# A change to a kernel

A Trainium2 kernel in raw Bass. Each change is traced through the code before it is run; then its result is given, and at the end why.

## The inputs

From the reference program:

~~~python
D_MODEL = 1024
BATCH = 1
SEQ = 1024
DEPTH = 2
HEAD_DIM = 64
ROPE_THETA = 500000.0
ROT_DIM = HEAD_DIM // 4
GRID_W = 64
EPS = 1e-6
NEG_INF = -1e30
QBLK = 128
A_HEADS = 3 * D_MODEL // (4 * HEAD_DIM)
A_WIDTH = A_HEADS * HEAD_DIM
A_PATTERNS = ((128, 1), (512, 4), (2048, 16))
B_GROUP_DIM = 64
B_GROUPS = D_MODEL // (4 * B_GROUP_DIM)
B_WIDTH = B_GROUPS * B_GROUP_DIM
B_CHUNK = 128
EVEN_IN = 3 * A_WIDTH + 2 * B_WIDTH
C_HEADS = D_MODEL // (2 * HEAD_DIM)
C_Q_RANK = D_MODEL // 4
C_KV_RANK = D_MODEL // 8
C_NOPE = HEAD_DIM
C_ROPE = HEAD_DIM // 2
C_V = HEAD_DIM
D_HEADS = D_MODEL // (2 * HEAD_DIM)
D_KV_HEADS = 2
D_GROUP = D_HEADS // D_KV_HEADS
D_THETA = 10000.0
ODD_IN = C_Q_RANK + C_KV_RANK + C_ROPE + (D_HEADS + 2 * D_KV_HEADS) * HEAD_DIM
N_EXPERTS = 16
EC_FACTOR = 2
EXPERT_FF = 512
DEPTH_2 = 1
CTX_LEN = 256
ATTN_WIDTH = D_MODEL // 2
N_Q_HEADS = ATTN_WIDTH // HEAD_DIM
N_KV_HEADS = N_Q_HEADS // 4
Q_PER_KV = N_Q_HEADS // N_KV_HEADS
WINDOW = 128
def setup_inputs(seed=0):
    out = dict(first_inputs(seed))
    for name, value in second_inputs(seed + 1).items():
        if name != "x":
            out[name + "_2"] = value
    return out
def setup_inputs(seed=0):
    import zlib
    import numpy as np
    out = dict(_drawn_inputs(seed))
    spreads = {}
    factors = {'norm_mix': 3.118,
     'even_gmlp_norm': 4.011,
     'even_b_spatial': 4.119,
     'odd_cq_norm': 8.0,
     'odd_ckv_norm': 8.0,
     'odd_dq_norm': 8.0,
     'odd_dk_norm': 8.0,
     'final_norm': 2.789,
     'ctx_2': 4.941,
     'norm1_g_2': 3.662,
     'sink_2': 8.0,
     'decay_w0_2': 3.373,
     'decay_w2_2': 3.79,
     'k_k_2': 64.0,
     'lnx_w_2': 64.0,
     'lnx_b_2': 200.0,
     'norm2_g_2': 8.0}
    for name, (base, spread) in spreads.items():
        noise = np.random.default_rng([zlib.crc32(name.encode()), seed]).standard_normal(out[name].shape)
        drawn = base * np.exp(spread * noise) if base else spread * noise
        out[name] = jnp.asarray(drawn.astype(out[name].dtype))
    for name, factor in factors.items():
        out[name] = (out[name] * factor).astype(out[name].dtype)
    return out
~~~

## The kernel

This version passes the check below. Parts that the changes do not touch are left out, as marked.

~~~python
from contextlib import contextmanager
import numpy as np
import concourse.bass as bass
from concourse import mybir
F32 = mybir.dt.float32
F32R = mybir.dt.float32r
U32 = mybir.dt.uint32
BF16 = mybir.dt.bfloat16
ALU = mybir.AluOpType
ACT = mybir.ActivationFunctionType
AX = mybir.AxisListType
P = 128
D = 1024
# ... lines 14 to 36 left out
    def __init__(self, q, pieces, v, bias, out, col=0, width=1024, head=0, fresh=False, stacked=None):
        self.q, self.pieces, self.v, self.bias, self.out = q, pieces, v, bias, out
        self.col, self.width, self.head, self.fresh, self.stacked = col, width, head, fresh, stacked
# ... lines 40 to 60 left out
    def at(self, name, kb, shape, dt=F32):
        self.n += 1
        nbytes = int(np.prod(shape[1:])) * (2 if dt == BF16 else 4)
        assert ARENA + kb * KB + nbytes <= 229344, (name, kb, shape)
        return self.nc.alloc_sbuf_tensor_at(f"{name}_{self.n}", shape, dt, offset=ARENA + int(kb * KB))
# ... lines 66 to 74 left out
def norm_rows(c, src, dst, tiles, gain, scr, source=None, result=None, columns=None):
# ... lines 76 to 123 left out
def transposes(c, groups, loads=()):
    nc, ps = c.nc, c.psum
    n = len(groups)
    with stage(nc, "block_transposed", "act_copied", "dve_copied", "loads_done") as (
# ... lines 128 to 152 left out
        def _(act):
            for i in range(1, n, 2):
                src, dst, scale, shift = copy(i, act)
                if scale is None:
                    act.activation(dst, src, ACT.Copy).then_inc(act_copied, 1)
# ... lines 158 to 177 left out
def cols_in_parts(c, rows, cols, tiles, chunks, turned=None, scale=None, shift=None, loads=(), by_class=()):
    ps = c.psum
    groups = [(h, k) for h in range(0, tiles, 4) for k in range(chunks)]
    with stage(c.nc, "block_transposed", "act_value_ready", "dve_value_ready", "high_ready", "low_ready",
# ... lines 182 to 209 left out
        def _(act):
            for i in range(len(groups)):
# ... lines 212 to 221 left out
                act.activation(hi, src, ACT.Copy).then_inc(high, 1)
        @block.vector
        def _(dve):
# ... lines 225 to 233 left out
            for i in range(len(groups)):
# ... lines 235 to 237 left out
                dve.tensor_tensor(lo, src, hi.bitcast(F32), ALU.subtract).then_inc(low, 1)
def linear(c, kt, units, weights, ring, evacuate):
    nc, ps = c.nc, c.psum
    on_act, act_evacuate, dve_evacuate = evacuate
    before = {u: sum(1 for v in range(u) if on_act(v) == on_act(u)) for u in range(len(units))}
# ... lines 243 to 279 left out
    def __init__(self, c, src, gain, kb, ring, tiles=TILES, source=None, first=None):
        self.src, self.gain, self.ring, self.source, self.first = src, gain, ring, source, first
# ... lines 282 to 289 left out
    def __init__(self, c, src, kb, rows, cols, gain, columns=None, shift=None, kept=None, loads=()):
        self.src, self.rows, self.ring, self.cols = src, rows, rows.shape[1], cols
# ... lines 292 to 302 left out
def project(c, cols, w_dram, spans, raw_kb, parts_kb, on_act, evacuate, kt=KT, tiles=TILES, rows=None, norm=None,
            scale=None, shift=None, turned=None, loads=(), store=None, tail=None, pool_first=None,
            dve_between=None, group_norms=(), stored_twice=False, dve_first=None):
    ps = c.psum
# ... lines 307 to 312 left out
    width = lambda n: spans[n // hk][1] - spans[n // hk][0]
# ... lines 314 to 353 left out
    with stage(c.nc, "weights_loaded_0", "weights_loaded_1", "high_ready", "low_ready", "unit_summed",
# ... lines 355 to 428 left out
        if pool_first is not None or (tail is not None and tail.parts):
            @block_.gpsimd
            def _(pool):
# ... lines 432 to 434 left out
                if tail is not None and tail.parts:
                    for t in range(tiles):
                        pool.wait_ge(tail_scaled, t + 1)
                        row = tail.rows[:, t % tail.ring]
                        pool.tensor_tensor(row, row, tail.shift[:], ALU.add).then_inc(tail_shifted, 1)
# ... lines 440 to 504 left out
        def _(act):
# ... lines 506 to 535 left out
            def cols_hi(g):
# ... lines 537 to 547 left out
                act.activation(to[0], src, ACT.Copy).then_inc(cols_high, 1)
# ... lines 549 to 619 left out
        def _(dve):
# ... lines 621 to 637 left out
            def split(n):
                for k in range(KP) if n == 0 else [slice(0, KP)]:
                    dve.wait_ge(high, k + 1 if n == 0 else split_at(n))
                    dve.tensor_tensor(part[:, n % 2, 1, k, 0:width(n)], raw[:, n % 2, k, 0:width(n)],
                                      part[:, n % 2, 0, k, 0:width(n)].bitcast(F32), ALU.subtract).then_inc(low, 1)
# ... lines 643 to 650 left out
            def cols_lo(g):
                src, to = place(g)
                dve.wait_ge(cols_high, g + 1)
                dve.tensor_tensor(to[1], src, to[0].bitcast(F32), ALU.subtract).then_inc(cols_low, 1)
            def scale_finished(t):
# ... lines 656 to 659 left out
                to, row, gains = tail.rows[:, t % tail.ring], tail.src[:, t], tail.gain_b[:]
                if tail.columns is not None:
                    to = to.rearrange("p (k q) -> p q k", k=tail.columns)
                    row, gains = (a.rearrange("p (q k) -> p q k", k=tail.columns) for a in (row, gains))
                dve.scalar_tensor_tensor(to, row, tail.st[:, 2, t:t + 1], gains, ALU.mult, ALU.mult)\
                   .then_inc(tail_scaled, 1)
            def copy_turned(t):
                for g in (2 * t, 2 * t + 1) if tail.parts else (2 * t,):
                    to, src = tail.turned_to(g), ps[:, tail.bank(g), :].rearrange("p (a b) -> p a b", b=P)
                    if tail.parts:
                        dve.wait_ge(tail_high, g + 1)
                        dve.tensor_tensor(to[1], src, to[0].bitcast(F32), ALU.subtract).then_inc(tail_low, 1)
# ... lines 672 to 745 left out
def attention(c, works, scale, tiles_kb, extra_kb, width, sink=None, bias=None, loads=()):
    nc, ps = c.nc, c.psum
# ... lines 748 to 763 left out
    with stage(nc, "scores_ready", "scores_taken", "probs_ready", "ring_turned", "act_turned", "dve_turned",
# ... lines 765 to 778 left out
        def _(pe):
# ... lines 780 to 822 left out
            def turn_out(i):
                pe.wait_ge(out_copied, i + 1)
                bank = slot_free(place["out", i])
                pe.transpose(bank[:, 0:P], ot_b[:, i % 2, :], c.ident[:]).then_inc(turned, 1)
# ... lines 827 to 840 left out
        def _(act):
# ... lines 842 to 848 left out
            def copy(i, a):
# ... lines 850 to 854 left out
                act.activation(pt_b[:, a, 0:m, :].rearrange("p a b -> p (a b)"), ps[:, 4 + g % 3, 0:m * P],
                               ACT.Copy).then_inc(act_turned, 1)
            def out_cols(i):
# ... lines 858 to 860 left out
                act.activation(ot_b[:, i % 2, :], ps[:, 7, 0:P], ACT.Copy).then_inc(out_copied, 1)
# ... lines 862 to 920 left out
def dilated_attention(c, qkT, vz, ag, bias, kb, stats_kb, loads, small):
    nc, ps, dram = c.nc, c.psum, c.dram
# ... lines 923 to 956 left out
    with stage(nc, "scores_ready", "scores_taken", "probs_ready", "ring_turned", "act_turned", "dve_turned", "weighted",
# ... lines 958 to 1003 left out
        def _(pe):
# ... lines 1005 to 1027 left out
            def turn(i):
                for u in (0, 1):
                    pe.wait_ge(probs_ready, 4 * i + 2 * u + 2)
                    bank = slot_free(place[i, u])
                    for a in (0, 1):
                        for ch in (0, 1):
                            col = (2 * a + ch) * P
# ... lines 1035 to 1071 left out
        def _(act):
# ... lines 1073 to 1087 left out
            def out_cols(i):
                act.wait_ge(weighted, i + 1)
                if near(i):
                    if i - 2 >= WIDE:
                        act.wait_ge(turned, place["out", i - 2] + 1)
                    act.activation(near_out[i % 2], ps[:, 7, 0:256], ACT.Copy).then_inc(out_copied, 1)
# ... lines 1094 to 1226 left out
    ps = c.psum
# ... lines 1228 to 1249 left out
    def __init__(self, c, x, gain, kb, stats_kb, where=None):
# ... lines 1251 to 1276 left out
class Modulation:
# ... lines 1278 to 1302 left out
        ps = self.c.psum
# ... lines 1304 to 1324 left out
    def on_scalar(self, act):
        for i in range(self.CHUNKS):
# ... lines 1327 to 1329 left out
            act.activation(self.rows[:, i % 2], self.c.psum[:, 4 + i % 2, :], ACT.Copy).then_inc(self.copied, 1)
# ... lines 1331 to 1341 left out
def experts(c, hT, wr, layer, ada_kb):
    nc, dram, ps = c.nc, c.dram, c.psum
# ... lines 1344 to 1387 left out
    with stage(nc, *ada.NAMES, "aff_cleared", "first_loaded", "pick_ready", "quarters_ready",
# ... lines 1389 to 1408 left out
        def _(pe):
# ... lines 1410 to 1429 left out
            pe.transpose(ps[:, 3, 16:32], chosen[:, 1], c.ident[0:16, 0:16]).then_inc(best_turned, 1)
# ... lines 1431 to 1440 left out
        def _(dve):
# ... lines 1442 to 1445 left out
            flat = ps[:, 0, 0:128].rearrange("p (t e) -> p t e", e=16)
# ... lines 1447 to 1449 left out
            dve.tensor_tensor(lg[:], flat, wide(sm[:, 0]), ALU.subtract).then_inc(max_off, 1)
# ... lines 1451 to 1473 left out
    with stage(nc, *[f"picked_{i}" for i in range(PICKS)], "picked_turned", "picked_high", "picked_low", "high_ready", "low_ready",
# ... lines 1475 to 1556 left out
        def _(act):
# ... lines 1558 to 1581 left out
            for n in range(len(pieces) + AHEAD):
                if n == 2:
                    picked_hi(0)
                if n < len(pieces):
# ... lines 1586 to 1589 left out
                    act.activation(part[:, n % PART_SLOTS, 0], raw[:, n % RAW_SLOTS], ACT.Copy).then_inc(high, 1)
                behind(n, gate_up_done, down_done)
        @block.vector
        def _(dve):
# ... lines 1594 to 1601 left out
            def picked_lo(e):
                for h in range(2):
                    dve.wait_ge(picked_high, 2 * e + h + 1)
                    lo, hi = (xT[:, i, 4 * h:4 * h + 4].rearrange("p a b -> p (a b)") for i in (1, 0))
                    dve.tensor_tensor(lo, ps[:, h, :], hi.bitcast(F32), ALU.subtract).then_inc(picked_low, 1)
            def down_done(e):
                if e + 1 < NE:
                    dve.wait_ge(act_high, e + 2)
                    lo, hi = (aT[:, i].rearrange("p a b -> p (a b)") for i in (1, 0))
                    dve.tensor_tensor(lo, ps[:, 4, :], hi.bitcast(F32), ALU.subtract).then_inc(act_low, 1)
            for n in range(len(pieces) + AHEAD):
                if n == 2:
                    picked_lo(0)
                if n < len(pieces):
                    dve.wait_ge(high, n + 1)
                    dve.tensor_tensor(part[:, n % PART_SLOTS, 1], raw[:, n % RAW_SLOTS],
                                      part[:, n % PART_SLOTS, 0].bitcast(F32), ALU.subtract).then_inc(low, 1)
                behind(n, gate_up_done, down_done)
def latent_heads(c, low, wq, wkv, qn, kn, qr, kr, vc):
    nc, ps = c.nc, c.psum
# ... lines 1622 to 1636 left out
    at = {x: u for u, x in enumerate(units)}
    with stage(nc, "summed", "act_copied", "dve_copied", "high_ready", "rotated", "dve_step") as (
# ... lines 1639 to 1692 left out
        def _(act):
            for u, (kind, n, h) in enumerate(units):
                if kind in in_parts:
                    act.wait_ge(summed, u + 1)
                    src, high, _, _, _ = target(u)
                    act.activation(high, src, ACT.Copy).then_inc(high_ready, 1)
                elif by_act(u):
                    act.wait_ge(summed, u + 1)
                    to = lowT[:, n, span(h)] if kind == "turned" else rows[:, n] if kind == "rotated" else vc[:, n]
                    act.activation(to, ps[:, u % 8, 0:256 if kind == "rotated" else 512], ACT.Copy)\
                       .then_inc(act_copied, 1)
        @block.vector
        def _(dve):
            step = Step(dve, dve_step)
            for u, (kind, n, h) in enumerate(units):
                if kind in in_parts:
                    dve.wait_ge(high_ready, high_at(u))
                    _, _, src, high, to = target(u)
                    dve.tensor_tensor(to, src, high.bitcast(F32), ALU.subtract).then_inc(dve_copied, 1)
# ... lines 1712 to 1714 left out
                if kind == "rotated" and n % 4 == 3:
                    dve.wait_ge(act_copied, act_at(u))
                    ts = slice(n - 3, n + 1)
# ... lines 1718 to 1721 left out
def odd_mixer(c, x):
# ... lines 1723 to 1731 left out
    def copy_out(a, b, t, act, p, step):
        if b <= 416:
            act.activation(square[:, t, 0:256], p[:, 0:256], ACT.Square, accum_out=sums[:, 0, 0, t:t + 1])
            act.activation(square[:, t, 256:384], p[:, 256:384], ACT.Square, accum_out=sums[:, 0, 1, t:t + 1])
            return act.activation(low[:, t, a:b], p, ACT.Copy)
        if b <= 928:
            return act.activation(dqk[:, t, a - 416:b - 416], p, ACT.Copy)
        act.activation(dqk[:, t, 512:640], p[:, 0:128], ACT.Copy)
        return act.activation(dv[:, t], p[:, 128:256], ACT.Copy)
# ... lines 1741 to 1746 left out
    q_tmp = [c.at("rope_tmp", kb, [P, TILES, 8, 16]) for kb in (118, 122, 194, 198)]
    k_tmp = [c.at("rope_tmp", 102 + i, [P, TILES, 2, 16]) for i in range(4)]
    def turn_heads(n, dve, step, wait_span):
        for at, h0, h1, tmp in ((3, 0, 8, q_tmp), (5, 8, 10, k_tmp)):
# ... lines 1751 to 1766 left out
    with stage(c.nc, "rooted", "dve_step") as (block, rooted, dve_step):
# ... lines 1768 to 1773 left out
        def _(dve):
# ... lines 1775 to 1780 left out
            for t in range(TILES):
                for kind, cols in ((0, slice(0, 256)), (1, slice(256, 384))):
# ... lines 1783 to 1789 left out
    half = [slice(0, 64), slice(64, 128)]
# ... lines 1791 to 1822 left out
def condition(c):
    nc, dram, ps = c.nc, c.dram, c.psum
# ... lines 1825 to 1828 left out
    flat = lambda a: a.rearrange("(r p) -> r p", p=P)
    rows = [(0, flat(dram["b_ada_2"][0])), (48, flat(dram["c_2"][0])), (56, flat(dram["c_ctx_2"])),
            (64, dram["decay_w0_2"][0].rearrange("a (r p) -> (a r) p", p=P)),
            (72, dram["iclr_a0_2"][0].rearrange("a (r p) -> (a r) p", p=P)),
            (80, flat(dram["k_k_2"][0])), (84, flat(dram["k_a_2"][0])),
            (88, dram["r_k_2"][0].rearrange("(r a) e -> r (a e)", a=2)), (92, flat(dram["norm2_g_2"][0]))]
    with stage(nc, "cleared", "loaded", "turned", "copied") as (block, cleared, loaded, turned, copied):
# ... lines 1836 to 1840 left out
        def _(sp):
# ... lines 1842 to 1844 left out
            for tap in range(3):
                cw = dram["conv_w_2"][0, tap]
                sp.dma_start(vb[14 * tap:14 * tap + 12, :], flat(cw[0:1536])).then_inc(loaded, 16)
# ... lines 1848 to 1850 left out
        def _(pe):
            pe.wait_ge(loaded, 16 * (len(rows) + 9))
            pe.transpose(ps[:, 0, 0:P], va[:], c.ident[:])
            pe.transpose(ps[:, 1, 0:P], vb[:], c.ident[:]).then_inc(turned, 1)
# ... lines 1855 to 1867 left out
def second_block(c, x, xf):
    nc, dram, ps = c.nc, c.dram, c.psum
# ... lines 1870 to 1883 left out
    v = c.at("v_rows", 86, [P, 2 + TILES, 128])
    kx = c.at("ctx_k_rows", 91, [P, 2, 256])
    qk = c.at("qk_rows", 93, [P, TILES, 768])
    def copy_out(a, b, t, act, p, step):
        if b <= 512:
            return act.activation(qk[:, t, a:b], p, ACT.Copy)
        act.activation(qk[:, t, 512:640], p[:, 0:128], ACT.Copy)
        return act.activation(v[:, 2 + t], p[:, 128:256], ACT.Copy)
    def copy_ctx(a, b, t, act, p, step):
        act.activation(kx[:, t, 0:128], p[:, 0:128], ACT.Copy)
        act.activation(kx[:, t, 128:192], p[:, 64:128], ACT.Copy)
        act.activation(kx[:, t, 192:256], p[:, 0:64], ACT.Copy)
        return act.activation(v[:, t], p[:, 128:256], ACT.Copy)
# ... lines 1897 to 1927 left out
    half = [slice(0, 64), slice(64, 128)]
# ... lines 1929 to 1947 left out
    def sigmoid(a, b, t, act, p, step):
        col = (a - 2464) % D
        return act.activation(gate[:, t, col:col + b - a], p, ACT.Sigmoid)
# ... lines 1951 to 1999 left out
def mlp(c, x, h, up_raw, down_raw, w_up, w_down, up, down, hidden, act_tmp, gated, gate):
    nc, dram, ps = c.nc, c.dram, c.psum
    steps = 4 * D // 256
    with stage(nc, "up_loaded_0", "up_loaded_1", "down_loaded_0", "down_loaded_1", "up_high", "up_split",
# ... lines 2004 to 2050 left out
        def _(act):
            def up_hi(s):
# ... lines 2053 to 2056 left out
                act.activation(up[:, 0], up_raw[:, s % 2], ACT.Copy).then_inc(up_high, 1)
            def down_hi(s):
# ... lines 2059 to 2062 left out
                act.activation(down[:, 0], down_raw[:, s % 2], ACT.Copy).then_inc(down_high, 1)
            def square(s, half):
                for i in (2 * half, 2 * half + 1):
# ... lines 2066 to 2075 left out
                    act.activation(hidden[:, 0, i % 2, half * 512:(half + 1) * 512], act_tmp[:, 1, i % 2],
                                   ACT.Copy).then_inc(hidden_high, 1)
# ... lines 2078 to 2090 left out
        def _(dve):
            def up_lo(s):
                dve.wait_ge(up_high, s + 1)
                dve.tensor_tensor(up[:, 1], up_raw[:, s % 2], up[:, 0].bitcast(F32), ALU.subtract)\
                   .then_inc(up_split, 1)
            def down_lo(s):
                dve.wait_ge(down_high, s + 1)
                dve.tensor_tensor(down[:, 1], down_raw[:, s % 2], down[:, 0].bitcast(F32), ALU.subtract)\
                   .then_inc(down_split, 1)
            def hidden_lo(s, half):
                for i in (2 * half, 2 * half + 1):
                    dve.wait_ge(hidden_high, 4 * s + i + 1)
                    cols = slice(half * 512, (half + 1) * 512)
                    dve.tensor_tensor(hidden[:, 1, i % 2, cols], act_tmp[:, 1, i % 2],
                                      hidden[:, 0, i % 2, cols].bitcast(F32), ALU.subtract)\
                       .then_inc(hidden_split, 1)
            def add(s, tiles):
                for i in range(2 * tiles[0], 2 * tiles[-1] + 2):
                    u = 16 * s + i
                    t, cols = i // 2, slice((i % 2) * 512, (i % 2 + 1) * 512)
# ... lines 2111 to 2115 left out
            def add_up(u):
                t, cols = u % 16 // 2, slice((u % 2) * 512, (u % 2 + 1) * 512)
# ... lines 2118 to 2137 left out
def rwkv(c, h, hc, w_in, conv, vT, first_raw):
    nc, dram, ps = c.nc, c.dram, c.psum
# ... lines 2140 to 2150 left out
    vctx, vlat = c.at("v_ctx_rows", 0.75, [P, 2, 512]), c.at("v_rows", 190.5, [P, TILES, 512])
    blocks = c.at("head_blocks", 206.5, [P, P])
    sc = c.at("bonus_rows", 207, [P, TILES, 8])
    ka = c.at("k_a_vectors", 207.25, [P, 2, 4])
    half = c.at("half_biases", 207.28125, [P, 16])
    rks = c.at("r_k_heads", 207.34375, [P, 4, 8])
# ... lines 2157 to 2162 left out
    before = [sum(len(x) for x in units[:p]) for p in range(15)]
    pieces = [(0, 512), (512, 1024), (1024, T_ALL)]
    v_groups = [(0, 2, vctx, 0), (2, 6, vlat, 0), (6, 10, vlat, 4)]
    with stage(nc, "weights_loaded_0", "weights_loaded_1", "high_ready", "low_ready", "edges_cleared", "summed",
# ... lines 2167 to 2182 left out
        def _(pool):
            for col in (0, CTX + 1, T_ALL + 2):
                pool.memset(ub[:, :, col:col + 1], 0.0).then_inc(edges, 1)
        @block.tensor
        def _(pe):
# ... lines 2188 to 2197 left out
            def turn_values(j):
                pe.wait_ge(convolved, V_AT + j + 1)
                pe.wait_ge(key_maxed, 12)
                for q, (t0, t1, _, _) in enumerate(v_groups):
# ... lines 2202 to 2204 left out
                    for t in range(t0, t1):
                        last = pe.transpose(ps[:, 6 + i % 2, (t - t0) * P:(t - t0 + 1) * P],
                                            rw[:, 8 + j, t * P:(t + 1) * P], c.ident[:])
# ... lines 2208 to 2225 left out
        def _(act):
            def split(p):
# ... lines 2228 to 2231 left out
                act.activation(part[:, p % 2, 0, :, 0:n], raw_of(p)[:, :, 0:n], ACT.Copy).then_inc(high, 1)
            split(0)
            for p, j in enumerate(order):
# ... lines 2235 to 2247 left out
                for i, (a, b, o) in enumerate(units[p]):
                    u = before[p] + i
                    act.wait_ge(summed, u + 1)
                    act.activation(ub[0:widths[j], p % 2, o:o + b - a], ps[0:widths[j], u % 6, 0:b - a], ACT.Copy)\
                       .then_inc(copied, 1)
                if 0 <= p - 1 - V_AT < 4:
                    i = p - 1 - V_AT
                    for q, (t0, t1, to, first) in enumerate(v_groups):
                        act.wait_ge(v_turned, 3 * i + q + 1)
                        act.activation(to[:, first:first + t1 - t0, i * P:(i + 1) * P],
                                       ps[:, 6 + (3 * i + q) % 2, 0:(t1 - t0) * P].rearrange("p (t n) -> p t n", n=P),
                                       ACT.Copy).then_inc(v_copied, 1)
# ... lines 2260 to 2263 left out
        def _(dve):
            step = Step(dve, dve_step)
            def split(p):
                n = widths[order[p]]
                dve.wait_ge(high, p + 1)
                dve.tensor_tensor(part[:, p % 2, 1, :, 0:n], raw_of(p)[:, :, 0:n],
                                  part[:, p % 2, 0, :, 0:n].bitcast(F32), ALU.subtract).then_inc(low, 1)
            split(0)
            step(dve.tensor_scalar(ka[:, 0], vT[:, 84:88], 0.5, None, ALU.mult),
                 dve.tensor_scalar(ka[:, 1], vT[:, 84:88], -0.5, 1.0, ALU.mult, ALU.add),
                 dve.tensor_scalar(half[:], vT[:, 64:80], 0.5, None, ALU.mult),
                 dve.memset(rate_bias[:], -DEC / 2), dve.memset(rks[:], 0.0), dve.memset(sc[:], 0.0))
            for n in range(8):
                r = slice(64 * (n % 2), 64 * (n % 2) + 64)
                step(dve.tensor_copy(rks[r, n // 2, n:n + 1], vT[r, 88 + n // 2:89 + n // 2]))
# ... lines 2279 to 2327 left out
    for n in range(4):
        b = Stream()
        b.lw, b.rate, b.F, b.e1, b.e3, b.kd = (c.at(name, 6 + 8 * n + i, [P, 2, P]) for i, name in enumerate((
            "log_decay", "rate", "running_log", "exp_after", "exp_inverse", "key")))
        b.ar = c.at("a_and_r", 12 + 8 * n, [P, 2, 2, P])
        b.bt, b.kt, b.bb, b.kb, b.rk = b.rate, b.e3, b.lw, b.F, b.kd
        H = 74 + 12.5 * n if n < 3 else 38
        b.LL = c.at("pairs", H, [P, 2, 2, 2, 2, 64])
        b.M = c.at("inverse", H + 4, [P, 4, 64])
        b.MT = c.at("inverse_turned", H + 5, [P, 4, 64])
        b.X = c.at("below_diagonal", H + 6, [P, 4, 32])
# ... lines 2339 to 2344 stand in the diff
        b.SG = c.at("state_decayed", H + 12, [P, 2, 64])
        b.ge = c.at("decay_to_end", 55.25 + n / 32, [P, 4])
        streams.append(b)
    tiles = [list(range(NT)), [1, 0] + list(range(NT - 1, 1, -1))]
    v_rows = lambda C, t, cols: vctx[C, t, cols] if t < 2 else vlat[C, t - 2, cols]
    scan(c, loads, tiles, streams, masks, rw, v_rows, y, sc, ka, half, rate_bias, rks, keep, eye, w2, DEC)
    hg = rw[0:96, 13, CTX:]
    sq = c.at("squares", 74, [P, TILES, 8, 64])
    lnw, lnb = c.at("lnx_w_rows", 90, [P, 512]), c.at("lnx_b_rows", 92, [P, 512])
# ... lines 2354 to 2359 left out
    with stage(nc, "variance_ready", "root_ready", "gate_open", "gates_ready", "gated", "gate_weights_loaded",
# ... lines 2361 to 2381 left out
        def _(dve):
# ... lines 2383 to 2386 left out
            step(dve.tensor_tensor(y4, y4, wide(st[:, 2]), ALU.subtract))
# ... lines 2388 to 2391 left out
            step(dve.tensor_tensor(y4, y4, wide(st[:, 2]), ALU.mult),
                 dve.tensor_tensor(sq[:], vlat[:].rearrange("p t (h e) -> p t h e", e=64), wide(sc[:]), ALU.mult))
# ... lines 2394 to 2414 left out
def scan(c, loads, tiles_of, streams, masks, rw, v_rows, y, sc, ka, half, rate_bias, rks, keep, eye, w2, DEC):
    nc, ps = c.nc, c.psum
    kk, r_, k_ = rw[:, 8:12, :], rw[:, 0:4, :], rw[:, 4:8, :]
    tok = lambda t: slice(t * P, (t + 1) * P)
    half_of = lambda par: slice(64 * par, 64 * par + 64)
    flat = lambda a: a[:].rearrange("p a b -> p (a b)")
# ... lines 2421 to 2423 left out
    HEADS = [(par, jj) for par in (0, 1) for jj in (0, 1)]
    slot = lambda par, jj: 2 * par + jj
    CH = [(cc, half_of(cc)) for cc in (0, 1)]
    def first_blocks(a, level, d):
        v = a.rearrange("p (g two n) -> p g two n", two=2, n=2 << level) if len(a.shape) == 2 else \
            a.rearrange("p h (g two n) -> p h g two n", two=2, n=2 << level)
        return v[:, :, d, :] if len(a.shape) == 2 else v[:, :, :, d, :]
    first_half = lambda d: slice(32 * d, 32 * d + 32)
# ... lines 2432 to 2438 stand in the diff
            block, dve_step, lora_loaded, tables_loaded, *sems):
        sem = [dict(zip(names, sems[i * len(names):(i + 1) * len(names)])) for i in range(4)]
        every = [(i // 2, i % 2, streams[i], sem[i], 2 * i) for i in range(4)]
        LAG = PHASES // 4
        @block.sync
        def _(sp):
            for to, source in loads[:4]:
                sp.dma_start(to, source).then_inc(lora_loaded, 16)
# ... lines 2447 to 2450 left out
        def _(pe):
            pe.wait_ge(lora_loaded, 64)
            def stream(d, g, b, s, A):
                B = A + 1
                order = (0, 1) if d == 0 else (1, 0)
                for i, t in enumerate(tiles_of[d]):
                    emit = t >= 2
                    if i >= 1:
                        pe.wait_ge(s["tile_done"], i)
                    for jj in (0, 1):
                        j = 2 * g + jj
                        for kind in (0, 1):
                            rows = slice(32 * kind, 32 * kind + 32)
                            last = pe.matmul(ps[:, A + kind, jj * P:(jj + 1) * P], w2[rows, d, j * P:(j + 1) * P],
# ... lines 2465 to 2469 left out
                    for kind, key in ((0, b.bt), (1, b.kt)):
                        for jj in (0, 1):
                            for cc, C in CH:
                                for par in (0, 1):
                                    o = (2 * kind + jj) * P
                                    last = pe.matmul(ps[C, A + par, o:o + P].rearrange("p (a n) -> p a n", a=2),
                                                     key[half_of(par), jj, C], b.ar[half_of(par), jj, :, C],
                                                     start=True, stop=True)
# ... lines 2478 to 2497 stand in the diff
                        n = 5 * i + level
                        pe.wait_ge(s["m_ready"], n + 1)
                        for par, jj in HEADS:
                            h4 = slot(par, jj)
                            for cc, C in CH:
                                last = pe.matmul(ps[C, A, h4 * 32:(h4 + 1) * 32], b.LL[C, par, 0, jj, 0, :],
                                                 first_blocks(b.M[C, h4], level, d), start=True, stop=True)
                        last.then_inc(s["x_done"], 1)
                        yield
                        if n == 4:
                            pe.wait_ge(s["x_wide_cleared"], 1)
                        if level == 0:
                            pe.wait_ge(s["lkv_copied"], i + 1)
                        pe.wait_ge(s["x_masked"], n + 1)
                        pe.wait_ge(s["mt_ready"], n + i + 1)
                        for h4 in range(4):
                            for cc, C in CH:
                                out = ps[C, B, h4 * 32:(h4 + 1) * 32]
                                if level < 4:
                                    last = pe.matmul(out, b.MT[C, h4], b.X[C, h4], start=True, stop=True)
                                else:
                                    last = pe.matmul(out, b.XW[C, h4], b.MT[C, h4, second_half(d)],
                                                     start=True, stop=True)
                        last.then_inc(s["m_done"], 1)
                        yield
                    pe.wait_ge(s["mt_ready"], 6 * i + 6)
                    if i == 0:
                        pe.wait_ge(s["state_cleared"], 1)
                    for q, cc in enumerate(order):
                        C, n = half_of(cc), 2 * i + q
                        if n:
                            pe.wait_ge(s["state_ready"], n)
                        for jj in (0, 1):
                            for par in (0, 1):
                                last = pe.matmul(ps[C, A + par, jj * 64:(jj + 1) * 64], b.ar[half_of(par), jj, 0, C],
                                                 b.S[half_of(par), n % 3, jj], start=True, stop=True)
                        last.then_inc(s["a_state_done"], 1)
                        yield
                        pe.wait_ge(s["z_ready"], n + 1)
                        for h4 in range(4):
                            last = pe.matmul(ps[C, A + cc, 256 + h4 * 64:256 + (h4 + 1) * 64], b.MT[C, h4], b.Z[C, h4],
# ... lines 2539 to 2542 left out
                        for jj in (0, 1):
                            for par in (0, 1):
                                col, h = (2 * jj + par) * 64, 4 * g + 2 * jj + par
                                out = ps[half_of(par), A + cc, 256 + jj * 64:256 + (jj + 1) * 64]
                                pe.matmul(out, b.tm[C, 0, col:col + 64], b.U[C, slot(par, jj)], start=True, stop=False)
                                last = pe.matmul(out, b.tm[C, 1, col:col + 64], v_rows(C, t, slice(h * 64, h * 64 + 64)),
# ... lines 2549 to 2551 left out
                    if emit:
                        pe.wait_ge(s["state_ready"], 2 * i + 2)
                        for q, cc in enumerate(order):
                            C = half_of(cc)
                            for jj in (0, 1):
                                for par in (0, 1):
                                    last = pe.matmul(ps[C, A + par, 128 + jj * 64:128 + (jj + 1) * 64],
                                                     b.ar[half_of(par), jj, 1, C],
                                                     b.S[half_of(par), (2 * i + q) % 3, jj],
                                                     start=(jj == 0), stop=False)
                        last.then_inc(s["y_started"], 1)
                    yield
                    if emit:
                        pe.wait_ge(s["y_started"], sum(1 for x in tiles_of[d][:i + 1] if x >= 2))
                        for jj in (0, 1):
                            for par in (0, 1):
                                h = 4 * g + 2 * jj + par
                                for cc, C in CH:
# ... lines 2570 to 2580 stand in the diff
        @block.scalar
        def _(act):
            def stream(d, g, b, s, A):
                B = A + 1
                for i, t in enumerate(tiles_of[d]):
                    act.wait_ge(s["lora_done"], i + 1)
                    for kind, dst in ((0, b.lw), (1, b.rate)):
                        for jj in (0, 1):
                            k = 8 * kind + 4 * d + 2 * g + jj
                            act.activation(dst[:, jj], ps[:, A + kind, jj * P:(jj + 1) * P], ACT.Tanh, scale=0.5,
# ... lines 2591 to 2595 left out
                    yield
                    act.wait_ge(s["running_ready"], i + 1)
                    act.activation(b.e3[:], b.F[:], ACT.Exp, scale=-1.0)
                    act.activation(b.ge[:], halves(b.F)[:, :, 63 if d == 0 else 0], ACT.Exp)
                    act.activation(b.e1[:], b.F[:], ACT.Exp).then_inc(s["exps_ready"], 1)
                    for _ in range(4):
                        yield
                    act.wait_ge(s["bk_turned"], i + 1)
# ... lines 2604 to 2610 stand in the diff
                        C = half_of(cc)
                        yield
                        act.wait_ge(s["u_done"], 2 * i + q + 1)
                        act.activation(b.U[C].rearrange("p h n -> p (h n)"), ps[C, A + cc, 256:512], ACT.Copy,
                                       scale=-1.0).then_inc(s["u_ready"], 1)
                        yield
                        yield
                    yield
# ... lines 2619 to 2621 left out
        def _(pool):
            def stream(d, g, b, s, A):
                pool.memset(b.S[:, 0], 0.0).then_inc(s["state_cleared"], 1)
                pool.wait_ge(s["state_cleared"], 1)
                pool.memset(b.XW[:, :, second_half(d)], 0.0).then_inc(s["x_wide_cleared"], 1)
                for i, t in enumerate(tiles_of[d]):
# ... lines 2628 to 2640 left out
                    pool.tensor_tensor(halves(b.bb), halves(b.bt), end(b.ge[:]), ALU.mult)
                    pool.tensor_tensor(halves(b.kb), halves(b.kt), end(b.ge[:]), ALU.mult)
                    pool.tensor_tensor(b.rk[:], r_[:, 2 * g:2 * g + 2, tok(t)], b.kd[:], ALU.mult)\
                        .then_inc(s["ends_scaled"], 1)
# ... lines 2645 to 2660 left out
        def _(dve):
            step = Step(dve, dve_step)
            dve.wait_ge(tables_loaded, 16 * (len(loads) - 4))
            def stream(d, g, b, s, A):
                B = A + 1
                pair = slice(2 * g, 2 * g + 2)
                wide = lambda a: a.unsqueeze(1).to_broadcast([P, 4, a.shape[-1]])
                mask = masks[d]
                for i, t in enumerate(tiles_of[d]):
                    emit = t >= 2
# ... lines 2671 to 2673 left out
                    way = slice(None) if d == 0 else slice(None, None, -1)
                    dve.tensor_tensor_scan(flat(b.F)[:, way], keep[:], flat(b.lw)[:, way], 0.0, ALU.mult, ALU.add)\
# ... lines 2676 to 2682 left out
                    to, before = (slice(1, 64), slice(0, 63)) if d == 0 else (slice(0, 63), slice(1, 64))
# ... lines 2684 to 2693 left out
                    dve.tensor_tensor(b.LL[:].rearrange("p a b j r n -> p (a b j) (r n)"),
                                      ps[:, A:A + 2, :].rearrange("p a (b n) -> p (a b) n", n=P),
# ... lines 2696 to 2700 left out
                    step(dve.tensor_tensor(b.MT[:].rearrange("p (a j) n -> p a j n", a=2), b.LL[:, :, 0, :, 0, :], near,
                                           ALU.mult))
                    dve.tensor_tensor(b.MT[:], b.MT[:], wide(eye[:]), ALU.add).then_inc(s["mt_ready"], 1)
                    dve.wait_ge(s["mt_ready"], 6 * i + 1)
                    dve.transpose(flat(b.M), flat(b.MT)).then_inc(s["m_ready"], 1)
                    yield
                    for level in range(5):
                        n = 5 * i + level
                        dve.wait_ge(s["x_done"], n + 1)
# ... lines 2710 to 2715 stand in the diff
                            dve.wait_ge(s["mt_ready"], 6 * i + 5)
                            target = b.MT[:, :, second_half(d)]
                            dve.tensor_tensor(target, target, ps[:, B, 0:128].rearrange("p (h n) -> p h n", h=4),
                                              ALU.add).then_inc(s["mt_ready"], 1)
                        else:
                            dve.wait_ge(s["m_ready"], n + 1)
                            target = first_blocks(b.M[:], level, d)
                            dve.tensor_tensor(target, target, ps[:, B, 0:128]
                                              .rearrange("p (h g n) -> p h g n", h=4, n=2 << level), ALU.add)\
                               .then_inc(s["m_ready"], 1)
                            dve.wait_ge(s["m_ready"], n + 2)
                            dve.transpose(flat(b.MT), flat(b.M)).then_inc(s["mt_ready"], 1)
                        yield
                    for q, cc in enumerate((0, 1) if d == 0 else (1, 0)):
                        C, n = half_of(cc), 2 * i + q
                        dve.wait_ge(s["a_state_done"], n + 1)
                        dve.tensor_tensor(b.Z[C].rearrange("p (a h) n -> p a (h n)", a=2), ps[C, A:A + 2, 0:128],
                                          b.LKV[C].rearrange("p (a h) n -> p a (h n)", a=2), ALU.add)\
                           .then_inc(s["z_ready"], 1)
                        yield
                        yield
                        dve.wait_ge(s["s_done"], n + 1)
                        dve.wait_ge(s["decayed"], n + 1)
                        dve.tensor_tensor(b.S[:, (n + 1) % 3], ps[:, A + cc, 256:384]
                                          .rearrange("p (j n) -> p j n", j=2), b.SG[:], ALU.add)\
                           .then_inc(s["state_ready"], 1)
                        yield
                    yield
                    if emit:
# ... lines 2745 to 2753 stand in the diff
                            dve.tensor_tensor(out, out, tile_y, ALU.add).then_inc(s["tile_done"], 1)
                        dve.wait_ge(s["tile_done"], i + 1)
                    else:
                        dve.nop().then_inc(s["tile_done"], 1)
                    yield
            take_turns([stream(*x) for x in every], LAG)
def rope_tables():
    pos = np.arange(S, dtype=np.float32)
# ... lines 2762 to 2766 left out
def even_bias():
    step = np.arange(384)[None, :] - P - np.arange(P)[:, None]
    held = (abs(step) <= 64).astype(np.int64) + (step % 4 == 0)
    wide = np.where(held > 0, np.log(np.maximum(held, 1)) * HD ** 0.5, NEG)
    col = np.arange(256)
    dist = (4 * (col % 64) + col // 64)[None, None, :] - np.array([0, 64, 128])[None, :, None] - np.arange(P)[:, None, None]
# ... lines 2773 to 2776 left out
    before, after = np.where(k >= q, 0, NEG), np.where(k <= q, 0, NEG)
# ... lines 2778 to 2781 left out
def scan_masks():
# ... lines 2783 to 2790 left out
    col = np.arange(32)
    for level in range(5):
        n = 2 << level
        for d in range(2):
            block = 2 * (col // n) + d
            out[d, :, 256 + 32 * level:288 + 32 * level] = a // n == (block + (1 if d == 0 else -1))[None, :]
# ... lines 2797 to 2807 left out
def build(nc, dram, out):
    c = Chip(nc, dram)
    result_stored = nc.alloc_semaphore("result_stored")
    c.ident = c.at("identity", 0, [P, P])
# ... lines 2812 to 2822 left out
    load(c, [(c.ident[:], dram["const_identity"]), (x_first[:], dram["x"][0].rearrange("(t p) d -> p t d", p=P)),
# ... lines 2824 to 2848 left out
~~~

## The check

Each version is built for the chip and then run in the instruction-level simulator with its race detector on. The run must end, and the outputs must be finite and agree with the reference within bounds. A version can fail by a data race, a semaphore race, a deadlock, NaN or inf, wrong values, a read of memory that it has not written, or a refusal by the build. The simulator fills memory that was never written with NaN and refuses most reads of bytes that still belong to an earlier tile. The race detector takes semaphore waits and drains, with what follows from them, as order. Queue order serves between TensorE's matmuls and transposes, except in the row-tile case below; on another engine it does not order a compute instruction's write after an earlier compute instruction's read, whatever the distance. It also counts as data races, when nothing orders them, two engines on one PSUM bank and 32-partition quadrant, reads included; two matmuls from different row tiles of one tiling mode into one bank and quadrant; and two Pool instructions in which different Q7 cores both read or both write the same 16 partitions, the cores being counted from each operand's start partition. A wait on an engine's compute instruction covers its earlier compute instructions. Most reads of SBUF or PSUM bytes last written under another tensor's name are refused, padding included.

## Change 1, to the kernel above

~~~diff
--- before.py
+++ after.py
@@ -2339,6 +2339,7 @@
         b.XW = c.at("below_diagonal_wide", WIDE + n, [P, 4, 64])
         b.tm = c.at("b_and_k_rows", H + 6.5, [P, 2, 256])
         b.LKV = c.at("L_k_v", H + 8.5, [P, 4, 64])
+        b.LB = c.at("L_k_v_and_bonus", H + 8.5, [P, 260])
         b.Z = c.at("a_state", H + 9.5, [P, 4, 64])
         b.U = b.LKV
         b.S = c.at("state", H + 10.5, [P, 3, 2, 64])
@@ -2432,7 +2433,7 @@
     second_half = lambda d: slice(32 - 32 * d, 64 - 32 * d)
     names = ("lora_done", "tanh_done", "log_ready", "running_ready", "exps_ready", "key_scaled", "key_ready", "scaled",
              "ends_scaled", "pairs_done", "pairs_masked", "bk_turned", "bk_copied", "lkv_done", "lkv_copied",
-             "mt_ready", "m_ready", "x_done", "x_masked", "x_wide_cleared", "m_done", "a_state_done", "z_ready",
+             "bonus_added", "mt_ready", "m_ready", "x_done", "x_masked", "x_wide_cleared", "m_done", "a_state_done", "z_ready",
              "u_done", "u_ready", "decayed", "s_done", "state_ready", "y_started", "y_done", "tile_done", "state_cleared")
     both = [f"{n}_{i}" for i in range(4) for n in names]
     with stage(nc, "dve_step", "lora_loaded", "tables_loaded", *both) as (
@@ -2478,20 +2479,24 @@
                     last.then_inc(s["pairs_done"], 1)
                     yield
                     yield
-                    pe.wait_ge(s["ends_scaled"], i + 1)
                     pe.wait_ge(s["pairs_masked"], i + 1)
-                    for n, src in enumerate((b.bb, b.kb)):
-                        for jj in (0, 1):
-                            col = n * 256 + jj * P
-                            last = pe.transpose(ps[:, A, col:col + P], src[:, jj], c.ident[:])
-                    last.then_inc(s["bk_turned"], 1)
                     for par, jj in HEADS:
                         h = 4 * g + 2 * jj + par
                         for cc, C in CH:
                             last = pe.matmul(ps[C, B, slot(par, jj) * 64:(slot(par, jj) + 1) * 64],
                                              b.LL[C, par, 1, jj, 0, :], v_rows(C, t, slice(h * 64, h * 64 + 64)),
                                              start=True, stop=True)
+                    pe.wait_ge(s["ends_scaled"], i + 1)
+                    if emit:
+                        for jj in (0, 1):
+                            last = pe.matmul(ps[:, B, 256:260], b.rk[:, jj], rks[:, 2 * g + jj, 4 * g:4 * g + 4],
+                                             start=(jj == 0), stop=(jj == 1))
                     last.then_inc(s["lkv_done"], 1)
+                    for n, src in enumerate((b.bb, b.kb)):
+                        for jj in (0, 1):
+                            col = n * 256 + jj * P
+                            last = pe.transpose(ps[:, A, col:col + P], src[:, jj], c.ident[:])
+                    last.then_inc(s["bk_turned"], 1)
                     yield
                     pe.wait_ge(s["bk_copied"], i + 1)
                     for level in range(5):
@@ -2570,11 +2575,9 @@
                                     out = ps[C, A + par, 128 + jj * 64:128 + (jj + 1) * 64]
                                     pe.matmul(out, b.LL[C, par, 0, jj, 1, :], b.U[C, slot(par, jj)],
                                               start=False, stop=False)
-                                    pe.matmul(out, b.LL[C, par, 1, jj, 1, :], v_rows(C, t, slice(h * 64, h * 64 + 64)),
-                                              start=False, stop=(jj == 1))
-                        for jj in (0, 1):
-                            last = pe.matmul(ps[:, A, 384:388], b.rk[:, jj], rks[:, 2 * g + jj, 4 * g:4 * g + 4],
-                                             start=(jj == 0), stop=(jj == 1))
+                                    last = pe.matmul(out, b.LL[C, par, 1, jj, 1, :],
+                                                     v_rows(C, t, slice(h * 64, h * 64 + 64)),
+                                                     start=False, stop=(jj == 1))
                         last.then_inc(s["y_done"], 1)
                     yield
             take_turns([stream(*x) for x in every], LAG)
@@ -2604,7 +2607,9 @@
                     act.activation(b.tm[:].rearrange("p a b -> p (a b)"), ps[:, A, :], ACT.Copy)\
                        .then_inc(s["bk_copied"], 1)
                     act.wait_ge(s["lkv_done"], i + 1)
-                    act.activation(flat(b.LKV), ps[:, B, 0:256], ACT.Copy, scale=-1.0).then_inc(s["lkv_copied"], 1)
+                    width = 260 if t >= 2 else 256
+                    act.activation(b.LB[:, 0:width], ps[:, B, 0:width], ACT.Copy, scale=-1.0)\
+                       .then_inc(s["lkv_copied"], 1)
                     for _ in range(11):
                         yield
                     for q, cc in enumerate((0, 1) if d == 0 else (1, 0)):
@@ -2710,6 +2715,11 @@
                         below = b.X[:] if level < 4 else b.XW[:, :, first_half(d)]
                         dve.tensor_tensor(below, ps[:, A, 0:128].rearrange("p (h n) -> p h n", h=4),
                                           wide(mask.levels[:, level]), ALU.mult).then_inc(s["x_masked"], 1)
+                        if emit and level == 3:
+                            bonus = sc[:, t - 2, 4 * g:4 * g + 4]
+                            dve.wait_ge(s["lkv_copied"], i + 1)
+                            dve.tensor_tensor(bonus, bonus, b.LB[:, 256:260], ALU.subtract)\
+                               .then_inc(s["bonus_added"], 1)
                         yield
                         dve.wait_ge(s["m_done"], n + 1)
                         if level == 4:
@@ -2745,9 +2755,8 @@
                         row = t - 2
                         out = y[:, row, 256 * g:256 * g + 256].rearrange("p (j a e) -> p a j e", a=2, e=64)
                         tile_y = ps[:, A:A + 2, 128:256].rearrange("p a (j e) -> p a j e", e=64)
-                        bonus = sc[:, row, 4 * g:4 * g + 4]
                         dve.wait_ge(s["y_done"], sum(1 for x in tiles_of[d][:i + 1] if x >= 2))
-                        step(dve.tensor_tensor(bonus, bonus, ps[:, A, 384:388], ALU.add))
+                        dve.wait_ge(s["bonus_added"], sum(1 for x in tiles_of[d][:i + 1] if x >= 2))
                         if i < tiles_of[1 - d].index(t):
                             dve.tensor_copy(out, tile_y).then_inc(s["tile_done"], 1)
                         else:
~~~

### Trace

1. Hunks in order.
 - Setup: a new tensor `b.LB`, name "L_k_v_and_bonus", [P, 260] F32 at `H + 8.5`. This is the offset of `b.LKV` ("L_k_v", [P, 4, 64]), and `b.Z` sits at `H + 9.5`.
 - Names: `bonus_added` is added per stream.
 - PE first part: the L·v matmuls into bank B move ahead of the transposes into bank A. The rk matmul moves here, into `ps[:, B, 256:260]`, for emit tiles. `lkv_done` now precedes `bk_turned`.
 - PE end: the rk matmul into `ps[:, A, 384:388]` goes, and `y_done` sits on the last v matmul.
 - ACT: the copy writes `b.LB[:, 0:width]` with width 256 or 260, in place of `flat(b.LKV)`.
 - DVE level 3: sc is updated from `b.LB[:, 256:260]` and increments `bonus_added`.
 - DVE end: the stepped bonus add is replaced by a wait on `bonus_added`.

2. Bytes. LB takes 260 × 4 = 1040 bytes per partition from `H + 8.5` KiB. LKV takes 4 × 64 × 4 = 1024 bytes from the same offset, so it ends at `H + 9.5`. LB's columns 256..259 are therefore the first 16 bytes of Z. The highest end is near H + 9.52 with H at most 99, well below the assertion bound. Overlapping placement at explicit offsets is already used: "squares" at 74 covers the stream-0 area at H = 74. The allocation itself raises no refusal from the printed assertion.

3. PE order at i = 0. `pairs_masked` >= 1 means that DVE has read `ps[:, A:A + 2]` and written LL. The eight L·v matmuls then write B columns 0..255, reading LL and v. `ends_scaled` >= 1 follows; it is attached to Pool's rk product, and the semaphore covers the bb and kb products before it. The transposes into A come after that wait and after `pairs_masked`. Both semaphores were waited on before, and neither producer's printed lines need `bk_turned` or `lkv_done`. No cycle appears for tile 0. ACT waits `bk_turned` and then `lkv_done`, and both come from the same PE burst.

4. Is the rk matmul sound on an emit tile? The stationary operand `b.rk[:, jj]` is [128, 128] and the moving operand is [128, 4], giving [128, 4] in bank B, 260 × 4 = 1040 bytes into a 2048-byte bank. With jj = 0 and start, the written bits of the bank are cleared but the data is kept. The L·v groups are already complete, each with start and stop, so no partial sum is lost. With jj = 1 it accumulates on columns 256..259. The Trainium skill's PSUM page states that the clearing touches bits only. The L·v values survive.

5. Bank B afterwards. The level-0 m matmul into B columns 0..127 waits `lkv_copied` >= i + 1, placed on the ACT copy that reads columns 0..259. The x matmul goes to A after `bk_copied`. The ACT read of B and the PE transposes into A are in different banks. No PSUM conflict arises here.

6. Sign and count of the bonus. ACT writes LB = −bonus, and DVE computes sc − (−bonus) = sc + bonus, the old sum. `bonus_added` rises once per emit tile. The end wait counts emit tiles up to i: for d = 0, i = 2 gives 1, i = 3 gives 2, and the last i = 9 gives 8. For d = 1 the tiles are [1, 0, 9, ..., 2], again 1 at i = 2. The increment at level 3 comes before that wait in the same DVE stream, so there is no deadlock.

7. Can Z overwrite LB's tail before it is read? DVE reads LB[:, 256:260] at level 3. The Z add waits `a_state_done` >= n + 1. PE gives that only after `mt_ready` >= 6i + 6, which DVE raises at level 4, later than the bonus operation. A wait on an engine's compute instruction covers its earlier compute instructions, so the order holds. In the other direction, ACT's width-260 write over the old Z bytes follows `lkv_done` of tile i, and PE issued that after its u matmuls of tile i − 1 had read Z. That closes as well.

8. Do two directions collide on sc? Tile 6 belongs to d = 0 at i = 6 and to d = 1 at i = 5. Streams of one g are two LAGs apart, half a period. The d = 1 stream has by then waited on its level-4 `mt_ready`, issued after its bonus operation, so the first update is covered. Tile 5 has still more distance. No race is seen.

9. Who reads the main 1024 bytes, and under which name? ACT at tile 0 (t = 0 for d = 0, width 256) runs `act.activation(b.LB[:, 0:width], ps[:, B, 0:width], ACT.Copy, scale=-1.0)`. The last writer's name for those bytes becomes "L_k_v_and_bonus". The Z add in DVE is unchanged: it reads `b.LKV[C].rearrange("p (a h) n -> p a (h n)", a=2)`, and `b.LKV` is the separate tensor "L_k_v".

10. Does anything write under "L_k_v" between the two? `b.U = b.LKV` writes that name, but U for chunk q is written after `u_done`, which needs `z_ready`, which the Z add itself raises. At i = 0, q = 0 no U write has happened. The visible code has no view that makes LKV a slice of LB; they come from two `c.at` calls, each with its own `alloc_sbuf_tensor_at`. The check refuses most reads of bytes last written under another tensor's name. So the first Z add, n = 0, reads `b.LKV` where "L_k_v_and_bonus" wrote last.

11. Is this met on every schedule? `z_ready` is needed by every stream at its first tile, and the copy always precedes the Z add through `lkv_copied` and the level-0 chain. Nothing conditional protects it; width 256 on the context tiles still goes through LB. The order between the two accesses is sound, so it is a matter of names and not a race.

12. Forecast. Values, counts, banks and waits hold. The decisive point is the Z add reading `b.LKV` after the ACT copy moved to the alias `b.LB`, in the first tile of the first stream and before any emit tile. The simulator is expected to refuse that read as another tensor's data.

Verdict before the run: it reads memory that it has not written, or goes out of bounds (chance of passing: 7 in 100).

### Result

The version read memory that it had not written, or went out of bounds.

~~~text
RuntimeError: Attempt to read data for sbuf tensor L_k_v_232_28504 (id: 237) accessed memory that's potentially conflicting with
  - L_k_v_and_bonus_233_28505 (line 65, 
~~~

## Trying a fix

Steps 9 to 11 found it: the message, cut after "(line 65, ", names L_k_v_232_28504 as the tensor read and L_k_v_and_bonus_233_28505 as the conflict. A repair can use one name for these bytes; the tail shares "a_state" bytes (step 2), and `b.Z` joins them.

~~~diff
--- before.py
+++ after.py
@@ -2339,7 +2339,6 @@
         b.XW = c.at("below_diagonal_wide", WIDE + n, [P, 4, 64])
         b.tm = c.at("b_and_k_rows", H + 6.5, [P, 2, 256])
-        b.LKV = c.at("L_k_v", H + 8.5, [P, 4, 64])
-        b.LB = c.at("L_k_v_and_bonus", H + 8.5, [P, 260])
-        b.Z = c.at("a_state", H + 9.5, [P, 4, 64])
+        b.LB = c.at("L_k_v_and_a_state", H + 8.5, [P, 512])
+        b.LKV, b.Z = (b.LB[:, a:a + 256].rearrange("p (h n) -> p h n", n=64) for a in (0, 256))
         b.U = b.LKV
         b.S = c.at("state", H + 10.5, [P, 3, 2, 64])
~~~

One 2048-byte tensor fills the old extents of `b.LKV` and `b.Z` exactly, up to `b.S`, so no space is added and no read crosses names. The bonus tail is read before Z overwrites it, ordered through `mt_ready` and `a_state_done`. The new risk is that `b.LKV`, `b.U` and `b.Z` become views, indexed with two subscripts or fewer, also in left-out lines; a hidden second fault is less likely. Chance of passing: 85 in 100.

The patched version passed the check.

The pass confirms that one tensor name removes the refusal, and that no second fault showed; the patched version was not run on a chip. The patch only quiets the check: addresses, waits and values are unchanged, and nothing of the change is given up. Whether `b.Z` had to join was not tested alone; in the printed lines each read of the tail follows the ACT write of it and each read of `b.Z` follows the DVE write of it, so the stated rule does not show that it had to. How left-out lines index the new views was a guess.

## Why change 1 failed

The deciding rule is the stated check: most reads of bytes last written under another tensor's name are refused, this one among them. Before the change, `flat(b.LKV)` and `b.U = b.LKV` kept every printed write of these bytes under the name that the `b.Z` add reads.

By the code a chip would see the right bytes: PE waits `lkv_copied` before the level-0 matmuls whose `m_done` DVE awaits, so the copy precedes the add.

The trace in hindsight. The forecast was right; the message as printed names the two tensors but neither the reading instruction nor the stream, so that the `b.Z` add is the first such read rests on the printed code. Steps 9 and 10 decided it, and step 11 showed that every stream meets the fault at its first tile. Recounted and sound: 1040 bytes against 1024, a 16-byte tail in `b.Z`, `bonus_added` from 1 at i = 2 to 8 at i = 9, tile 6 at i = 6 and i = 5. Step 8 rested partly on the value of `PHASES`, which is not printed. The trace named no second fault, and the patched version keeps the moved matmuls, the level-3 bonus and its waits. Its pass settles for the simulator the doubts on `b.Z`'s tail, bank B and `sc`.

To carry over. When a change writes through a second tensor whose bytes overlap the first, padding included, find every read of the shared bytes under either name and the last write before it; under this check most such reads are refused, however well they are ordered, if that last write went through the other tensor's name. Views of one tensor share its name.
